# A change to a kernel

A Trainium2 kernel in Tile for eight cores. Each change is traced through the code before it is run; then its result is given, and at the end why.

## The reference

~~~python
import jax, jax.numpy as jnp
from jax import lax
import numpy as np
D_MODEL = 1024
BATCH = 1
SEQ = 512
DEPTH = 2
GRID_W = 64
CTX_LEN = 256
N_HEADS = 16
HEAD_DIM = D_MODEL // N_HEADS
NA_ROWS = 8
NA_COLS = 16
CONV_WIDTH = 3
FFN_HIDDEN = -(-8 * D_MODEL // (3 * 256)) * 256
EPS = 1e-6
NEG_INF = -1e30
kernel_name = "hybrid_conv_natten_prefix_dit"
def _rms_norm(x, g):
    xf = x.astype(jnp.float32)
    y = xf * lax.rsqrt(jnp.mean(xf * xf, axis=-1, keepdims=True) + EPS)
    return (y * g.astype(jnp.float32)).astype(x.dtype)
def _modulate(h, shift, scale):
    return h * (1 + scale) + shift
def _swiglu(h, w_in, w_out):
    gate, up = jnp.split(h @ w_in, 2, axis=-1)
    return (jax.nn.silu(gate) * up) @ w_out
def _short_conv_mixer(h, w_in, conv_w, w_out):
    b_gate, c_gate, u = jnp.split(h @ w_in, 3, axis=-1)
    z = c_gate * u
    n = z.shape[1]
    pad = CONV_WIDTH // 2
    zp = jnp.pad(z, ((0, 0), (pad, pad), (0, 0)))
    zc = sum(conv_w[j] * zp[:, j:j + n] for j in range(CONV_WIDTH))
    return (b_gate * zc) @ w_out
def _qkv_heads(h, w_qkv, g_q, g_k):
    q, k, v = jnp.split(h @ w_qkv, 3, axis=-1)
    shp = h.shape[:-1] + (N_HEADS, HEAD_DIM)
    return _rms_norm(q.reshape(shp), g_q), _rms_norm(k.reshape(shp), g_k), v.reshape(shp)
def _neighbourhood_attention(h, hc, w_qkv, g_q, g_k, rpb, w_out, with_ctx_out):
    bsz, n, _ = h.shape
    rows = n // GRID_W
    kh = min(NA_ROWS, rows)
    scale = HEAD_DIM ** -0.5
    q, k, v = _qkv_heads(h, w_qkv, g_q, g_k)
    qc, kc, vc = _qkv_heads(hc, w_qkv, g_q, g_k)
    q_g = q.reshape(bsz, rows, GRID_W, N_HEADS, HEAD_DIM)
    k_g = k.reshape(bsz, rows, GRID_W, N_HEADS, HEAD_DIM)
    v_g = v.reshape(bsz, rows, GRID_W, N_HEADS, HEAD_DIM)
    col = jnp.arange(GRID_W)
    col_start = jnp.clip(col - NA_COLS // 2, 0, GRID_W - NA_COLS)
    col_ok = (col[None, :] >= col_start[:, None]) & (col[None, :] < col_start[:, None] + NA_COLS)
    dc = jnp.clip(col[None, :] - col[:, None] + NA_COLS - 1, 0, 2 * NA_COLS - 2)
    def row_block(r):
        r_start = jnp.clip(r - kh // 2, 0, rows - kh)
        q_r = lax.dynamic_index_in_dim(q_g, r, axis=1, keepdims=False)
        k_r = lax.dynamic_slice_in_dim(k_g, r_start, kh, axis=1)
        v_r = lax.dynamic_slice_in_dim(v_g, r_start, kh, axis=1)
        dr = r_start + jnp.arange(kh) - r + NA_ROWS - 1
        bias = rpb[:, dr][:, :, dc].astype(jnp.float32)
        bias = jnp.where(col_ok[None, None], bias, NEG_INF).transpose(0, 2, 1, 3)
        s_win = jnp.einsum('bqhd,brkhd->bhqrk', q_r, k_r,
                           preferred_element_type=jnp.float32) * scale + bias[None]
        s_ctx = jnp.einsum('bqhd,bchd->bhqc', q_r, kc,
                           preferred_element_type=jnp.float32) * scale
        s = jnp.concatenate([s_win.reshape(bsz, N_HEADS, GRID_W, kh * GRID_W), s_ctx], axis=-1)
        p = jax.nn.softmax(s, axis=-1).astype(v.dtype)
        p_win = p[..., :kh * GRID_W].reshape(bsz, N_HEADS, GRID_W, kh, GRID_W)
        p_ctx = p[..., kh * GRID_W:]
        return (jnp.einsum('bhqrk,brkhd->bqhd', p_win, v_r)
                + jnp.einsum('bhqc,bchd->bqhd', p_ctx, vc))
    o = lax.map(row_block, jnp.arange(rows))
    o = jnp.moveaxis(o, 0, 1).reshape(bsz, n, D_MODEL)
    y = o @ w_out
    if not with_ctx_out:
        return y, None
    sc = jnp.einsum('bqhd,bkhd->bhqk', qc, kc, preferred_element_type=jnp.float32) * scale
    pc = jax.nn.softmax(sc, axis=-1).astype(vc.dtype)
    oc = jnp.einsum('bhqk,bkhd->bqhd', pc, vc).reshape(bsz, hc.shape[1], D_MODEL)
    return y, oc @ w_out
def setup_float32(seed: int = 0) -> dict:
    key = jax.random.key(0)
    ks = jax.random.split(key, 18)
    D = D_MODEL
    n_conv = (DEPTH + 1) // 2
    n_attn = DEPTH // 2
    def nrm(k, shape):
        return jax.random.normal(k, shape, jnp.float32)
    def lin(k, shape, fan_in, gain=1.0):
        return nrm(k, shape) * (gain * fan_in ** -0.5)
    def norm_gain(k, shape):
        return 1.0 + 0.05 * nrm(k, shape)
    return {
        "x": nrm(ks[0], (BATCH, SEQ, D)),
        "c": nrm(ks[1], (BATCH, D)),
        "ctx": nrm(ks[2], (BATCH, CTX_LEN, D)),
        "c_ctx": nrm(ks[3], (D,)),
        "w_ada": lin(ks[4], (DEPTH, D, 6 * D), D, 0.5),
        "b_ada": 0.02 * nrm(ks[5], (DEPTH, 6 * D)),
        "norm_mix": norm_gain(ks[6], (DEPTH, D)),
        "norm_ffn": norm_gain(ks[7], (DEPTH, D)),
        "conv_w_in": lin(ks[8], (n_conv, D, 3 * D), D),
        "conv_w": lin(ks[9], (n_conv, CONV_WIDTH, D), CONV_WIDTH),
        "conv_w_out": lin(ks[10], (n_conv, D, D), D),
        "attn_w_qkv": lin(ks[11], (n_attn, D, 3 * D), D),
        "attn_q_norm": norm_gain(ks[12], (n_attn, HEAD_DIM)),
        "attn_k_norm": norm_gain(ks[13], (n_attn, HEAD_DIM)),
        "attn_rpb": 0.02 * nrm(ks[14], (n_attn, N_HEADS, 2 * NA_ROWS - 1, 2 * NA_COLS - 1)),
        "attn_w_out": lin(ks[15], (n_attn, D, D), D),
        "ffn_w_in": lin(ks[16], (DEPTH, D, 2 * FFN_HIDDEN), D),
        "ffn_w_out": lin(ks[17], (DEPTH, FFN_HIDDEN, D), FFN_HIDDEN),
    }
def reference_float32(x, c, ctx, c_ctx, w_ada, b_ada, norm_mix, norm_ffn,
              conv_w_in, conv_w, conv_w_out,
              attn_w_qkv, attn_q_norm, attn_k_norm, attn_rpb, attn_w_out,
              ffn_w_in, ffn_w_out):
    for i in range(DEPTH):
        update_ctx = i < DEPTH - 1
        j = i // 2
        mod = jax.nn.silu(c) @ w_ada[i] + b_ada[i]
        mod_c = jax.nn.silu(c_ctx) @ w_ada[i] + b_ada[i]
        sh1, sc1, g1, sh2, sc2, g2 = jnp.split(mod[:, None, :], 6, axis=-1)
        sh1c, sc1c, g1c, sh2c, sc2c, g2c = jnp.split(mod_c, 6, axis=-1)
        h = _modulate(_rms_norm(x, norm_mix[i]), sh1, sc1)
        hc = _modulate(_rms_norm(ctx, norm_mix[i]), sh1c, sc1c)
        if i % 2 == 0:
            y = _short_conv_mixer(h, conv_w_in[j], conv_w[j], conv_w_out[j])
            yc = _short_conv_mixer(hc, conv_w_in[j], conv_w[j], conv_w_out[j]) if update_ctx else None
        else:
            y, yc = _neighbourhood_attention(h, hc, attn_w_qkv[j], attn_q_norm[j], attn_k_norm[j],
                                             attn_rpb[j], attn_w_out[j], update_ctx)
        x = x + g1 * y
        x = x + g2 * _swiglu(_modulate(_rms_norm(x, norm_ffn[i]), sh2, sc2), ffn_w_in[i], ffn_w_out[i])
        if update_ctx:
            ctx = ctx + g1c * yc
            ctx = ctx + g2c * _swiglu(_modulate(_rms_norm(ctx, norm_ffn[i]), sh2c, sc2c),
                                      ffn_w_in[i], ffn_w_out[i])
    return x
_drawn_inputs = setup_float32
def setup_float32(seed=0):
    import zlib
    import numpy as np
    out = dict(_drawn_inputs(seed))
    spreads = {}
    factors = {'ctx': 2.89, 'norm_ffn': 2.809, 'attn_q_norm': 8.0, 'attn_k_norm': 8.0, 'attn_rpb': 200.0}
    for name, (base, spread) in spreads.items():
        noise = np.random.default_rng([zlib.crc32(name.encode()), seed]).standard_normal(out[name].shape)
        drawn = base * np.exp(spread * noise) if base else spread * noise
        out[name] = __import__('jax').numpy.asarray(drawn.astype(out[name].dtype))
    for name, factor in factors.items():
        out[name] = (out[name] * factor).astype(out[name].dtype)
    return out
def setup_inputs():
    return {k: jnp.asarray(v).astype(jnp.bfloat16) for k, v in setup_float32(0).items()}
def reference(**inputs):
    out = reference_float32(**{k: v.astype(jnp.float32) for k, v in inputs.items()})
    return jax.tree.map(lambda v: v.astype(jnp.bfloat16), out)
~~~

## The kernel

This version passes the check below. Parts that the changes do not touch are left out, as marked.

~~~python
from concourse import mybir
import concourse.bass as bass
from concourse.masks import make_identity
AF = mybir.ActivationFunctionType
ALU = mybir.AluOpType
AX = mybir.AxisListType
BF = mybir.dt.bfloat16
F32 = mybir.dt.float32
ALL = ("core_a", "core_b", "hbm")
GROUPS = [list(range(8))]
EPS = 1e-6
NEG = -1e30
D = 1024
HID = 2816
HS = HID // 8
def input_shard_spec():
    return {
        "c": (None, ALL),
        "c_ctx": (ALL,),
        "w_ada": (None, ALL, None),
        "conv_w": (None, None, ALL),
        "conv_w_out": (None, None, ALL),
        "attn_rpb": (None, ALL, None, None),
        "attn_w_out": (None, None, ALL),
        "ffn_w_out": (None, ALL, None),
    }
def kernel(tc, ins, outs):
# ... lines 28 to 30 left out
    with ExitStack() as es:
        sb = es.enter_context(tc.sbuf_pool(name="sb", bufs=1))
        wk = es.enter_context(tc.sbuf_pool(name="wk", bufs=2))
        pp = es.enter_context(tc.psum_pool(name="pp", bufs=6))
        pa = es.enter_context(tc.psum_pool(name="pa", bufs=2))
        def big():
            return pp.tile([128, 512], F32, name="mm")
        def aux(dt=F32):
            return pa.tile([128, 512 if dt == F32 else 1024], dt, name="aux" if dt == F32 else "auxb", tag="aux")
        def pers(shape, dt, name, tag=None):
            return sb.tile(shape, dt, name=name, tag=tag or name)
        ET = mybir.EngineType
# ... lines 43 to 45 left out
        CH = ["A", "B", "C"]
        PW = 262
# ... lines 48 to 55 left out
        oall = {"B": zall["A"], "C": zall["B"]}
        h3all = {"B": h1all["A"], "C": h1all["B"]}
        rs1 = {"B": rs0["A"], "C": rs0["B"]}
        fin = {"B": zall["C"], "C": rs0["C"]}
# ... lines 60 to 63 left out
        def send(dst, src, **kw):
            s = cc.sems[semi[0]]
            semi[0] += 1
            inc = cc.remote_dma_broadcast_einops(dst, src, remote_sem=s, **kw)
            cc.wait_inc(s, inc, acquire=[dst])
        AG = "R p f -> S p R f"
        A2A = "R p S f -> S p R f"
        SYNC = mybir.DependencyInfo(mybir.DependencyClass.Sync, mybir.DependencyReason.DATA)
        gate_on = [None]
        def gate(ins):
            gate_on[0] = ins
        def load(dst, src):
            i = nc.sync.dma_start(out=dst, in_=src)
            if gate_on[0] is not None:
                tc.add_manual_dep(i.ins, gate_on[0].ins.name, SYNC, reason="dma pacing")
                gate_on[0] = None
            return i
# ... lines 81 to 84 left out
        xtok = pers([96, 1024], BF, "xtok")
        wci = pers([128, 8, 3, 128], BF, "wci")
        xown = pers([128, 6, 128], BF, "xown")
        wco = pers([128, 8, 128], BF, "wco")
# ... lines 89 to 97 left out
        def load_wada(l, qs):
            for q in qs:
                load(wada[l][:, 1024 * q:1024 * q + 1024], ins["w_ada"][l, :, 1024 * q:1024 * q + 1024])
        def load_wco(q):
            load(wco[:, 4 * q:4 * q + 4], ins["conv_w_out"][0, 512 * q:512 * q + 512].rearrange("(k p) c -> p k c", p=128))
        def load_wci(j):
            for q in range(2):
                load(wci[:, 4 * q:4 * q + 4, j, :],
                     ins["conv_w_in"][0, 512 * q:512 * q + 512, bass.ds(pid_sp * 128 + j * 1024, 128)].rearrange("(k p) c -> p k c", p=128))
        load_wada(0, (0,))
# ... lines 108 to 117 left out
        def load_wfi(l, qs):
            if len(wfi) <= l:
                wfi.append(pers([128, 8, 2, HS], BF, "wfi%d" % l, tag="wfi"))
            for q in qs:
                for g in range(2):
                    load(wfi[l][:, 2 * q:2 * q + 2, g, :],
                         ins["ffn_w_in"][l, 256 * q:256 * q + 256, bass.ds(pid_sp * HS + g * HID, HS)].rearrange("(k p) c -> p k c", p=128))
        def load_wfo(l):
            wo = pers([128, 3, D], BF, "wfo%d" % l, tag="wfo")
            for k in range(2):
                load(wo[:, k, :], ins["ffn_w_out"][l, 128 * k:128 * k + 128, :])
            load(wo[0:96, 2, :], ins["ffn_w_out"][l, 256:352, :])
            wfo.append(wo)
        ident = pers([128, 128], BF, "ident")
        make_identity(nc, ident[:])
        identf = pers([128, 128], F32, "identf")
        ones = pers([128, 128], BF, "ones")
        nc.vector.memset(ones[:], 1.0)
        epst = pers([128, 1], F32, "epst")
        nc.vector.memset(epst[:], EPS)
        mhalf = pers([128, 4], F32, "mhalf")
        nc.vector.memset(mhalf[:], -0.5)
        bd = pers([128, 128], BF, "bd")
        sc = pers([128, 2], BF, "silc")
        ce = pers([128, 2], F32, "ce")
# ... lines 143 to 147 left out
        def ada(l, blocks):
            ps = aux()
            for i, b in enumerate(blocks):
                nc.tensor.matmul(ps[:, 2 * i:2 * i + 2], wada[l][:, 128 * b:128 * b + 128], sc[:], start=True, stop=True)
            return ps
        ss = pers([96, 2], F32, "ss")
        jk1 = wk.tile([96, 512], BF, name="jk1", bufs=1)
        jk2 = wk.tile([96, 512], BF, name="jk2", bufs=1)
        nc.scalar.activation(jk1[:], xtok[:, 0:512], AF.Square, accum_out=ss[:, 0:1])
        nc.vector.scalar_tensor_tensor(out=jk2[:], in0=xtok[:, 512:1024], scalar=1.0, in1=xtok[:, 512:1024], op0=ALU.mult, op1=ALU.mult, accum_out=ss[:, 1:2])
        sst = pers([96, 1], F32, "sst")
        nc.vector.tensor_add(sst[:], ss[:, 0:1], ss[:, 1:2])
# ... lines 160 to 163 left out
        ps = ada(0, range(16))
# ... lines 165 to 168 left out
        nc.vector.tensor_scalar_mul(dgx[:], ident[0:96, 0:96], rst[:])
        ptx = [big() for _ in range(2)]
        for k in range(8):
            nc.tensor.matmul(ptx[k // 4][:, 96 * (k % 4):96 * (k % 4) + 96], xtok[:, 128 * k:128 * k + 128], dgx[:], start=True, stop=True)
        xs = pers([128, 3, 8, 32], BF, "xs")
        ptv = [p_[:, 0:384].rearrange("p (k c) -> p k c", c=96) for p_ in ptx]
# ... lines 175 to 177 left out
        def send_x(t):
            send(xall[CH[t]].rearrange("p r k c -> p r (k c)"), xs[:, t].rearrange("p k c -> p (k c)"), repeat=AG)
# ... lines 180 to 182 left out
        PB = pers([128, 128], F32, "PB")
        nc.vector.tensor_copy(PB[:], psb[:, 0:128])
        def warm(n, src=None):
            w_ = aux()
            for _ in range(n):
                nc.tensor.matmul(w_[:], ones[:], src if src is not None else wci[:].rearrange("p k j c -> p (k j c)")[:, 0:512], start=True, stop=True)
        warm(5, wada[0][:, 0:512])
        mod0 = pers([128, 16, 2], F32, "mod0")
        nc.vector.tensor_reduce(out=mod0[:].rearrange("p b c -> p (b c)"), in_=modr0[:].rearrange("p r f -> p f r"), axis=AX.X, op=ALU.add)
        nc.vector.tensor_add(mod0[:], mod0[:], PB[:, 0:16].unsqueeze(2).to_broadcast([128, 16, 2]))
        sA = pers([128, 8, 2], F32, "sA")
        nc.vector.scalar_tensor_tensor(out=sA[:], in0=mod0[:, 8:16, :], scalar=1.0, in1=PB[:, 96:104].unsqueeze(2).to_broadcast([128, 8, 2]), op0=ALU.add, op1=ALU.mult)
        for k in range(8):
            src = ptv[k // 4][:, k % 4, 32:96].rearrange("p (t c) -> p t c", c=32)
            if k < 4:
                nc.vector.tensor_scalar(out=xs[:, 1:3, k, :], in0=src, scalar1=sA[:, k, 0:1], scalar2=mod0[:, k, 0:1], op0=ALU.mult, op1=ALU.add)
            else:
                gx = nc.scalar.activation(xs[:, 1:3, k, :], src, AF.Identity, bias=mod0[:, k, 0:1], scale=sA[:, k, 0:1])
# ... lines 201 to 207 left out
        for k in range(8):
            if k % 3 == 2:
                nc.scalar.activation(xa[:, :, k, :], xa[:, :, k, :], AF.Identity, bias=mod0[:, k, 1:2], scale=sA[:, k, 1:2])
            else:
                nc.vector.tensor_scalar(out=xa[:, :, k, :], in0=xa[:, :, k, :], scalar1=sA[:, k, 1:2], scalar2=mod0[:, k, 1:2], op0=ALU.mult, op1=ALU.add)
        J = pers([31, 55], BF, "J")
        nc.gpsimd.memset(J[:], 0.0)
# ... lines 215 to 219 left out
        def keep_ge(ap, n, step, base, cm):
            nc.gpsimd.affine_select(out=ap, in_=ap, pattern=[[step, n]], compare_op=ALU.is_ge, fill=NEG, base=base, channel_multiplier=cm)
# ... lines 222 to 227 left out
        def tok_rc(ap):
            return ap.rearrange("p (r c) -> p r c", c=32)
        def tok_cr(ap):
            return ap.rearrange("p (c r) -> p r c", r=8)
# ... lines 232 to 236 left out
        def zview(ch, s):
            if ch == "A":
                return zt["A"][:, s:s + 256].rearrange("p (r c) -> p r c", c=32)
            o = 32 if ch == "C" else 0
            return zt["X"][:, s:s + 512].rearrange("p (r c) -> p r c", c=64)[:, :, o:o + 32]
        def conv_mm(ch, j):
            p_ = big()
            for k in range(8):
                nc.tensor.matmul(p_[:, 0:256], wci[:, k, j, :], xall[ch][:, :, k, :], start=(k == 0), stop=(k == 7))
            return p_
        def conv_cu(ch):
            pu = conv_mm(ch, 2)
            u = wk.tile([128, 256], F32, name="u")
            nc.scalar.copy(u[:], pu[:, 0:256])
            pc = conv_mm(ch, 1)
            nc.vector.tensor_mul(zview(ch, 1), tok_rc(pc[:, 0:256]), tok_rc(u[:]))
        def conv_b(ch):
            a = wk.tile([128, 256], F32, name="za")
            nc.scalar.mul(tok_rc(a[:]), zview(ch, 1), cw[:, 1:2])
            a2 = wk.tile([128, 256], F32, name="za2")
            nc.vector.scalar_tensor_tensor(out=tok_rc(a2[:]), in0=zview(ch, 0), scalar=cw[:, 0:1], in1=tok_rc(a[:]), op0=ALU.mult, op1=ALU.add)
            a3 = wk.tile([128, 256], F32, name="za3")
            nc.vector.scalar_tensor_tensor(out=tok_rc(a3[:]), in0=zview(ch, 2), scalar=cw[:, 2:3], in1=tok_rc(a2[:]), op0=ALU.mult, op1=ALU.add)
            pb = conv_mm(ch, 0)
            zs = pers([128, 256], BF, "zs" + ch)
# ... lines 262 to 270 left out
        def norm_a(x1, s_ap, sh_ap, nm):
            pay = pers([128, PW], BF, "pay" + nm)
            sq = wk.tile([128, 256], BF, name="sq")
            nc.scalar.activation(sq[:], x1, AF.Square)
            nc.vector.tensor_scalar_mul(pay[:, 0:256], x1, s_ap)
            nc.vector.tensor_copy(pay[:, 256:257], sh_ap)
            nc.vector.memset(pay[:, 257:258], 0.0)
            return pay, sq
        def norm_b(ps_, dst, after=None):
            pay, sq = ps_
            ps = aux()
            for t in range(2):
                nc.tensor.matmul(ps[:, t:t + 1], sq[:, 128 * t:128 * t + 128], ones[:, 0:1], start=True, stop=True)
            nc.vector.tensor_copy(pay[:, 258:260], ps[:, 0:2])
            g_ = nc.vector.tensor_sub(pay[:, 260:262], ps[:, 0:2], pay[:, 258:260])
            send(dst[:], pay[:], repeat=AG)
            if after:
                gate(g_)
                after()
        def rn_a(all_):
            ms = wk.tile([128, 2], F32, name="ms")
            nc.vector.tensor_reduce(out=ms[:], in_=all_[:, :, 258:262].rearrange("p r (l t) -> p t r l", l=2), axis=AX.XY, op=ALU.add)
            ms2 = wk.tile([128, 2], F32, name="ms2")
            nc.vector.tensor_scalar(out=ms2[:], in0=ms[:], scalar1=1.0 / D, scalar2=EPS, op0=ALU.mult, op1=ALU.add)
            r_ = wk.tile([128, 2], F32, name="r_")
            nc.gpsimd.tensor_tensor(out=r_[:], in0=ms2[:], in1=mhalf[:, 0:2], op=ALU.pow)
            return r_
        def rn_d(r_):
            dd = wk.tile([128, 256], BF, name="dd")
            for t in range(2):
                nc.vector.tensor_scalar_mul(dd[:, 128 * t:128 * t + 128], ident[:], r_[:, t:t + 1])
            return dd
        def rn_b(dd):
            ps = aux()
            nc.tensor.matmul(ps[:, 0:256], ones[:], dd[:], start=True, stop=True)
            rb = wk.tile([128, 256], F32, name="rb")
            nc.scalar.copy(rb[:], ps[:, 0:256])
            return rb
        def own_mod(recv, l, j0, nj):
            m = pers([128, nj, 2], F32, "om%d_%d" % (l, j0))
            nc.vector.tensor_reduce(out=m[:].rearrange("p b c -> p (b c)"), in_=recv[:].rearrange("p r f -> p f r"), axis=AX.X, op=ALU.add)
            n_ = min(nj, 6)
            nc.vector.tensor_add(m[:, 0:n_], m[:, 0:n_], PBo[:, 6 * l + j0:6 * l + j0 + n_].unsqueeze(2).to_broadcast([128, n_, 2]))
            if nj > 6:
                nc.vector.tensor_add(m[:, 6:7], m[:, 6:7], PBo[:, 5:6].unsqueeze(2).to_broadcast([128, 1, 2]))
            return m
        def scaled(m_ap, g_ap, nm):
            s = pers([128, 2], F32, nm)
            nc.vector.scalar_tensor_tensor(out=s[:], in0=m_ap, scalar=1.0, in1=g_ap.to_broadcast([128, 2]), op0=ALU.add, op1=ALU.mult)
            return s
        ada_ps = {}
        def ada_mm(srcs, i0, nm):
            if nm not in ada_ps:
                ada_ps[nm] = aux()
            for i, (w_, b) in enumerate(srcs):
                nc.tensor.matmul(ada_ps[nm][:, 2 * (i0 + i):2 * (i0 + i) + 2], w_[:, 128 * b:128 * b + 128], sc[:], start=True, stop=True)
        def ada_fin(nj, dst, nm):
            mp = pers([128, 8, nj, 2], F32, "mpo" + nm)
            g_ = nc.vector.tensor_copy(mp[:], ada_ps[nm][:, 0:16 * nj].rearrange("p (j s c) -> p s j c", j=nj, s=8))
            send(dst[:], mp[:].rearrange("p s j c -> p s (j c)"), rearrange=A2A)
            return g_
# ... lines 332 to 334 left out
        PC = pers([128, 35], F32, "PC")
# ... lines 336 to 355 left out
        def residual_x():
            pt = aux(BF)
            for t in range(4):
                nc.tensor.transpose(pt[:, 128 * t:128 * t + 128], xown[:, 2 + t, :], ident[:])
            for i, ch in enumerate("BC"):
                nc.scalar.copy(tok_cr(xT[ch][:]), pt[:, 0:512].rearrange("p (r c) -> p r c", c=64)[:, :, 32 * i:32 * i + 32])
        x1 = {}
        def conv_out(ch):
            who = 1 if ch == "A" else 0
            ps = big()
            for k in range(8):
                nc.tensor.matmul(ps[:, 0:256], wco[:, k, :], zall[ch][:, k, :], start=(k == 0), stop=(k == 7))
            x1[ch] = pers([128, 256], F32, "x1" + ch)
            nc.vector.scalar_tensor_tensor(out=x1[ch][:], in0=ps[:, 0:256], scalar=om0[:, 0, who:who + 1], in1=xT[ch][:], op0=ALU.mult, op1=ALU.add)
            return norm_a(x1[ch][:], s2_0[:, who:who + 1], om0[:, 1, who:who + 1], "1" + ch)
        Rb = pers([31, 30], BF, "Rb")
        gG = pers([128, 1], F32, "gG")
        U = pers([16, 40, 30], BF, "U")
        TB = pers([16, 15, 2, 80], BF, "TB")
        SEG = {}
        tb_ops = []
        def u_mm(g):
            d0, nd = ((0, 16), (16, 16), (32, 8))[g]
            pu = big()
            for i in range(nd):
                d = d0 + i - 8
                s0 = 31 - d
                nc.tensor.matmul(pu[0:16, 30 * i:30 * i + 30], J[:, s0:s0 + 16], Rb[:], start=True, stop=True)
            nc.scalar.copy(U[:, d0:d0 + nd, :].rearrange("p d f -> p (d f)"), pu[0:16, 0:30 * nd])
        o = 0
# ... lines 386 to 391 left out
        def tb(n):
            for _ in range(n):
                d, w, M, h, o = tb_ops.pop(0)
                uin = U[:, d + 8:d + 8 + w, :].rearrange("p w (h a) -> p h a w", h=2)
                nc.gpsimd.tensor_tensor(out=TB[:, :, h, o:o + w], in0=uin[:, h], in1=M.unsqueeze(1).to_broadcast([16, 15, w]), op=ALU.add)
        wada.append(pers([128, 6144], BF, "wada1", tag="wada"))
        def load_w1a():
            load(w5[:], ins["w_ada"][0, :, 5120:6144])
            load_wada(1, range(6))
# ... lines 401 to 404 left out
        residual_x()
        norm_b(nA, h1all["A"], lambda: (load_wfi(0, (2, 3)), load_wfo(0)))
        u_mm(2)
        warm(2)
        nB = conv_out("B")
        nc.vector.memset(bd[:], 0.0)
        nc.vector.memset(bd[0:64, 0:64], 1.0)
        nc.vector.memset(bd[64:128, 64:128], 1.0)
        nc.vector.tensor_copy(identf[:], ident[:])
        nc.vector.scalar_tensor_tensor(out=gG[:], in0=PC[:, 30:31], scalar=0.125, in1=PC[:, 31:32], op0=ALU.mult, op1=ALU.mult)
        nC = conv_out("C")
        norm_b(nB, h1all["B"], lambda: load_w1a())
        nc.scalar.preload_act_table_set("silu_and_others")
        wqkv = pers([128, 8, 3, 128], BF, "wqkv", tag="wqkv")
        wao = pers([128, 8, 128], BF, "wao", tag="wao")
        def load_wqkv():
            for j in (1, 2, 0):
                for q in range(2):
                    load(wqkv[:, 4 * q:4 * q + 4, j, :],
                         ins["attn_w_qkv"][0, 512 * q:512 * q + 512, bass.ds(pid_sp * 128 + j * 1024, 128)].rearrange("(k p) c -> p k c", p=128))
        def load_wao():
            for q in range(2):
                load(wao[:, 4 * q:4 * q + 4], ins["attn_w_out"][0, 512 * q:512 * q + 512].rearrange("(k p) c -> p k c", p=128))
        KT = ((0, 128), (128, 128), (256, 96))
        def ffn(l, all_, dst, hooks, rb=None, late=False, out_phase=None):
            def hook(n):
                for f in hooks.get(n, ()):
                    f()
            hid = wk.tile([128, 3, 256], BF, name="hid", bufs=2)
            if rb is None:
                r_ = rn_a(all_)
            else:
                rb = rb()
            for m, (o, n) in enumerate(KT):
                pg, pu = big(), big()
                for ks in ((range(4), range(4, 6), range(6, 8)) if late and m == 0 else (range(8),)):
                    for p_, g in ((pg, 0), (pu, 1)):
                        for k in ks:
                            nc.tensor.matmul(p_[0:n, 0:257], wfi[l][:, k, g, o:o + n], all_[:, k, 0:257], start=(k == 0), stop=(k == 7))
                if rb is None:
                    rb = rn_b(rn_d(r_))
                bg = wk.tile([128, 2], F32, name="bg", bufs=4)
                nc.vector.tensor_copy(bg[0:n, 0:1], pg[0:n, 256:257])
                tg = wk.tile([128, 256], F32, name="tg")
                nc.vector.tensor_mul(tg[0:n, :], pg[0:n, 0:256], rb[0:n, :])
                sg = wk.tile([128, 256], F32, name="sg")
                nc.scalar.activation(sg[0:n, :], tg[0:n, :], AF.Silu, bias=bg[0:n, 0:1])
                nc.vector.tensor_copy(bg[0:n, 1:2], pu[0:n, 256:257])
                tu = wk.tile([128, 256], F32, name="tu")
                nc.vector.tensor_mul(tu[0:n, :], pu[0:n, 0:256], rb[0:n, :])
                nc.vector.scalar_tensor_tensor(out=hid[0:n, m, :], in0=tu[0:n, :], scalar=bg[0:n, 1:2], in1=sg[0:n, :], op0=ALU.add, op1=ALU.mult)
                hook("m%d" % m)
            if out_phase:
                return out_phase(hid)
            part = wk.tile([128, 8, 256], BF, name="part", bufs=2)
            pso = {}
            def o_mm(mp, mm, ks):
                if mp not in pso:
                    pso[mp] = big()
                m = 2 * mp + mm
                for k in ks:
                    n = KT[k][1]
                    nc.tensor.matmul(pso[mp][:, 256 * mm:256 * mm + 256], wfo[l][0:n, k, 128 * m:128 * m + 128], hid[0:n, k, :], start=(k == 0), stop=(k == 2))
            def o_ev(mp):
                eng = nc.scalar.copy if mp % 2 == 0 else nc.vector.tensor_copy
                return eng(part[:, 2 * mp:2 * mp + 2, :].rearrange("p a f -> p (a f)"), pso[mp][:])
            for mp in range(4):
                o_mm(mp, 0, (0, 1))
# ... lines 473 to 480 left out
            gate_on[0] = None
        def ffn_sum(rs, g_ap, xin, xout):
            ps = big()
            for r in range(8):
                nc.tensor.matmul(ps[:, 0:256], ident[:], rs[:, r, :], start=(r == 0), stop=(r == 7))
            nc.vector.scalar_tensor_tensor(out=xout, in0=ps[:, 0:256], scalar=g_ap, in1=xin, op0=ALU.mult, op1=ALU.add)
        x2 = {c: pers([128, 256], F32, "x2" + c) for c in CH}
        m1 = {}
        nrm = {}
        def sum2_a(ch):
            who = 1 if ch == "A" else 0
            ffn_sum(rs0[ch], m1["om"][:, 6, who:who + 1], x1[ch][:], x2[ch][:])
            nrm["2" + ch] = norm_a(x2[ch][:], m1["s1"][:, who:who + 1], m1["om"][:, 0, who:who + 1], "2" + ch)
        def sum2_b(ch):
            norm_b(nrm["2" + ch], h2all[ch], load_ffn1 if ch == "C" else None)
        def load_ffn1():
            load_wfi(1, range(4))
            load_wfo(1)
        def mods1():
            om = m1["om"] = own_mod(modr2, 1, 0, 7)
            m1["s1"] = scaled(om[:, 1, :], PBo[:, 13:14], "s1_1")
            m1["s2"] = scaled(om[:, 4, :], PBo[:, 15:16], "s2_1")
        rn = {}
        def pre_a(nm, all_):
            return lambda: rn.__setitem__(nm, rn_a(all_))
        def pre_d(nm):
            return lambda: rn.__setitem__(nm, rn_d(rn[nm]))
        def pre_b(nm):
            return lambda: rn.__setitem__(nm, rn_b(rn[nm]))
        a1 = [(wada[1], b) for b in range(48)] + [(w5, b) for b in range(8)]
        a1o = list(range(56))
        def ada1(lo, hi):
            return lambda: ada_mm(a1[lo:hi], lo, "1")
        ffn(0, h1all["A"], rs0["A"], {"m0": [lambda: norm_b(nC, h1all["C"]), pre_a("1B", h1all["B"]), lambda: tb(2)],
                                      "m1": [pre_d("1B"), lambda: tb(2)],
                                      "m2": [pre_b("1B"), ada1(48, 56), ada1(0, 8)],
                                      "o0": [ada1(8, 24)], "o1": [ada1(24, 40), lambda: tb(2)], "o2": [ada1(40, 48)], "o3": [lambda: ada_fin(7, modr2, "1")], "end": [load_wqkv]}, late=True)
        ffn(0, h1all["B"], rs0["B"], {"m0": [lambda: tb(2), pre_a("1C", h1all["C"])], "m1": [pre_d("1C"), mods1, lambda: sum2_a("A"), lambda: tb(2)],
                                      "m2": [pre_b("1C"), lambda: sum2_b("A"), lambda: tb(2)], "end": [load_wao]}, rb=lambda: rn["1B"])
        Bias = pers([128, 8, 2, 80], BF, "Bias")
        for r in range(8):
            nc.sync.dma_start(out=Bias[16 * r:16 * r + 16, :, :, :], in_=TB[:, 7 - r:15 - r, :, :])
        ffn(0, h1all["C"], rs0["C"], {"m0": [pre_a("A", h2all["A"])], "m1": [lambda: sum2_a("B"), pre_d("A")], "m2": [lambda: sum2_b("B"), pre_b("A")]}, rb=lambda: rn["1C"])
        nc.scalar.preload_act_table_set("natural_log_exp_and_others")
        qn = pers([128, 512], BF, "qn")
        kn = pers([128, 512], BF, "kn")
        knc = pers([128, 256], BF, "knc")
        vT = pers([128, 512], BF, "vT")
        vTc = pers([128, 256], BF, "vTc")
        OFF = {"A": 0, "B": 0, "C": 256}
        pj = {}
        rbs = {}
        tt = {}
        sqq = {}
        def q_mm(ch, j):
            ps = pj[j] = big()
            for k in range(8):
                nc.tensor.matmul(ps[:, 0:257], wqkv[:, k, j, :], h2all[ch][:, k, 0:257], start=(k == 0), stop=(k == 7))
        def q_t(ch, j):
            ps = pj[j]
            rb = rbs[ch]
            bq = wk.tile([128, 1], F32, name="bq", bufs=6)
            nc.vector.tensor_copy(bq[:], ps[:, 256:257])
            t = wk.tile([128, 256], F32, name="qt", bufs=4)
            nc.vector.tensor_mul(t[:], ps[:, 0:256], rb[:])
            if j == 2:
                dst = vTc[:] if ch == "A" else vT[:, OFF[ch]:OFF[ch] + 256]
                nc.vector.tensor_scalar_add(dst, t[:], bq[:])
                return
            sq = wk.tile([128, 256], BF, name="sqq", bufs=3)
            nc.scalar.activation(sq[:], t[:], AF.Square, bias=bq[:])
            tt[j] = (t, bq, sq)
            if j == 0:
                tt["q2"] = wk.tile([128, 256], F32, name="qt2", bufs=1)
                nc.vector.tensor_scalar(out=tt["q2"][:], in0=t[:], scalar1=bq[:], scalar2=gG[:, 0:1], op0=ALU.add, op1=ALU.mult)
        rqs = {}
        def q_n1(ch, j):
            p2 = aux()
            nc.tensor.matmul(p2[:, 0:256], bd[:], tt[j][2][:], start=True, stop=True)
            ln = wk.tile([128, 256], F32, name="ln")
            nc.scalar.activation(ln[:], p2[:, 0:256], AF.Ln, bias=epst[:], scale=1.0 / 64)
            rq = rqs[j] = wk.tile([128, 256], F32, name="rq")
            nc.scalar.activation(rq[:], ln[:], AF.Exp, scale=-0.5)
        def q_n2(ch, j):
            off = OFF[ch]
            t, bq, _ = tt[j]
            r_ = rqs[j]
            if j == 1:
                dst = knc[:] if ch == "A" else kn[:, off:off + 256]
                nc.vector.scalar_tensor_tensor(out=dst, in0=t[:], scalar=bq[:], in1=r_[:], op0=ALU.add, op1=ALU.mult)
            else:
                nc.vector.tensor_mul(qn[:, off:off + 256].rearrange("p (j r c) -> p j r c", j=2, r=8),
                                     tt["q2"][:].rearrange("p (j c r) -> p j r c", j=2, r=8), r_[:].rearrange("p (j c r) -> p j r c", j=2, r=8))
        V = pers([128, 7, 128], BF, "V")
        BLK = ((0, 64), (64, 128), (192, 128), (320, 128), (448, 64))
        def v_blk(bs):
            pt = aux(BF)
            for i, b in enumerate(bs):
                o, n = BLK[b] if b < 5 else (128 * (b - 5), 128)
                nc.tensor.transpose(pt[0:n, 128 * i:128 * i + 128], (vT if b < 5 else vTc)[:, o:o + n], ident[:])
            for i, b in enumerate(bs):
                n = BLK[b][1] if b < 5 else 128
                nc.vector.tensor_copy(V[0:n, b, :], pt[0:n, 128 * i:128 * i + 128])
        opay = {c: pers([128, 256], BF, "opay" + c) for c in "BC"}
        st = {}
        def att_s(j, h):
            hs = slice(64 * h, 64 * h + 64)
            ps = big()
            off = 0
            offs = []
            lq = qn[hs, 128 * j:128 * j + 128]
            nc.tensor.matmul(ps[:, 0:256], lq, knc[hs, :], start=True, stop=True)
            offs = [(0, 128, 5), (128, 128, 6)]
            off = 256
            for bi in ((1, 0) if j == 0 else (0, 1)):
                b = j + bi
                c0, n = BLK[b]
                so, sw = SEG[("0ii3"[j], bi)]
                nc.tensor.matmul(ps[:, off:off + n], lq, kn[hs, c0:c0 + n], start=True, stop=False)
                nc.tensor.matmul(ps[:, off:off + n], ident[:], Bias[:, :, h, so:so + sw].rearrange("p r w -> p w r"), start=False, stop=True)
                offs.append((off, n, b))
                off += n
            nm = wk.tile([128, 1], F32, name="nm", bufs=4)
            nc.vector.tensor_reduce(out=nm[:], in_=ps[:, 0:off], axis=AX.X, op=ALU.max, negate=True)
            st[j, h] = (ps, nm, offs, off)
        def att_e(j, h):
            ps, nm, offs, nt = st[j, h]
            P = wk.tile([128, 512], BF, name="P", bufs=4)
            sm = wk.tile([128, 1], F32, name="sm", bufs=4)
            nc.scalar.activation(P[:, 0:nt], ps[:, 0:nt], AF.Exp, bias=nm[:], accum_out=sm[:])
            st[j, h] = (P, sm, offs)
        def att_t(j, h, eng=0):
            P, sm, offs = st[j, h]
            pT = pp.tile([128, 1024], BF, name="pT", tag="mm")
            for i, (o, n, b) in enumerate(offs):
                nc.tensor.transpose(pT[0:n, 128 * i:128 * i + 128], P[:, o:o + n], ident[:])
            PT = wk.tile([128, 512], BF, name="PT", bufs=3)
            cp = nc.vector.tensor_copy if eng else nc.scalar.copy
            if offs[3][1] == 128:
                cp(PT[:], pT[:, 0:512])
            else:
                cp(PT[:, 0:384], pT[:, 0:384])
                cp(PT[0:64, 384:512], pT[0:64, 384:512])
            st[j, h] = (PT, sm, offs)
        po = {}
        def att_o(j, h):
            hs = slice(64 * h, 64 * h + 64)
            PT, sm, offs = st[j, h]
            if h == 0:
                po[j] = (big(), wk.tile([128, 128], BF, name="ob"))
            pq, ob = po[j]
            for i, (o, n, b) in enumerate(offs):
                nc.tensor.matmul(pq[:, hs], PT[0:n, 128 * i:128 * i + 128], V[0:n, b, hs], start=(i == 0), stop=(i == 3))
            rc = wk.tile([128, 1], F32, name="rc", bufs=4)
            nc.vector.reciprocal(rc[:], sm[:])
            nc.vector.tensor_scalar_mul(ob[:, hs], pq[:, hs], rc[:])
        def att_f(j):
            ob = po[j][1]
            pf = aux(BF)
            nc.tensor.transpose(pf[:, 0:128], ob[:], ident[:])
            c = "BC"[j // 2]
            nc.vector.tensor_copy(opay[c][:, 128 * (j % 2):128 * (j % 2) + 128].rearrange("p (c r) -> p r c", r=8),
                                  pf[:, 0:128].rearrange("p (r c) -> p r c", c=16))
            if j % 2 == 1:
                send(oall[c][:], opay[c][:], repeat=AG)
        rbs["A"] = rn["A"]
        q_mm("A", 1)
        q_mm("A", 2)
        q_t("A", 1)
        pre_a("B", h2all["B"])()
        q_t("A", 2)
        q_mm("B", 1)
        q_n1("A", 1)
        pre_d("B")()
        q_mm("B", 0)
        rbs["B"] = rn_b(rn["B"])
        q_n2("A", 1)
        q_t("B", 1)
        sum2_a("C")
        q_mm("B", 2)
        q_n1("B", 1)
        sum2_b("C")
        q_t("B", 0)
        warm(3)
        v_blk((5, 6))
        q_n1("B", 0)
        q_t("B", 2)
        q_n2("B", 1)
        warm(2)
        v_blk((0, 1))
        q_n2("B", 0)
        pre_a("C", h2all["C"])()
        q_mm("C", 1)
        att_s(0, 0)
        att_e(0, 0)
        pre_d("C")()
        att_s(0, 1)
        rbs["C"] = rn_b(rn["C"])
        att_e(0, 1)
        q_mm("C", 2)
        q_t("C", 1)
        q_n1("C", 1)
        att_t(0, 0)
        q_t("C", 2)
        q_mm("C", 0)
        q_n2("C", 1)
        att_t(0, 1)
        att_o(0, 0)
        q_t("C", 0)
        att_s(1, 0)
        att_e(1, 0)
        att_o(0, 1)
        q_n1("C", 0)
        att_s(1, 1)
        v_blk((2, 3, 4))
        att_e(1, 1)
        q_n2("C", 0)
        att_f(0)
        x3 = {}
        def attn_out(c):
            ps = big()
            for k in range(8):
                nc.tensor.matmul(ps[:, 0:256], wao[:, k, :], oall[c][:, k, :], start=(k == 0), stop=(k == 7))
            x3[c] = pers([128, 256], F32, "x3" + c)
            nc.vector.scalar_tensor_tensor(out=x3[c][:], in0=ps[:, 0:256], scalar=m1["om"][:, 2, 0:1], in1=x2[c][:], op0=ALU.mult, op1=ALU.add)
            nrm["3" + c] = norm_a(x3[c][:], m1["s2"][:, 0:1], m1["om"][:, 3, 0:1], "3" + c)
        order = [(j, h) for j in range(1, 4) for h in range(2)]
        n_it = len(order)
        for i in range(n_it + 2):
            if i + 2 < n_it:
                att_s(*order[i + 2])
            if i < n_it:
                warm(1)
                att_t(*order[i], eng=(i % 3 == 2))
            if i + 2 < n_it:
                att_e(*order[i + 2])
            if i == 5:
                attn_out("B")
            if 1 <= i <= n_it:
                att_o(*order[i - 1])
            if i == n_it:
                norm_b(nrm["3B"], h3all["B"])
            if i in (3, 5, 7):
                att_f(order[i - 2][0])
        warm(10)
        nc.scalar.preload_act_table_set("silu_and_others")
        x4 = {c: pers([128, 256], F32, "x4" + c) for c in "BC"}
        og = out[0].rearrange("(r c) d -> c r d", c=64)
        def fin_a(c):
            ffn_sum(rs1[c], m1["om"][:, 5, 0:1], x3[c][:], x4[c][:])
        def fin_b(c):
            i = "BC".index(c)
            pt = aux()
            for t in range(2):
                nc.tensor.transpose(pt[:, 128 * t:128 * t + 128], x4[c][:, 128 * t:128 * t + 128], identf[:])
            fp = pers([128, 2, 128], BF, "fp" + c)
            nc.vector.tensor_copy(fp[:].rearrange("p t f -> p (t f)"), pt[:, 0:256])
            fv = fin[c][:].rearrange("p r f -> p (r f)").rearrange("p (t r f) -> p t r f", t=2, r=8)
            send(fv, fp[:], repeat="R p t f -> S p t R f")
            for t in range(2):
                for hf in range(2):
                    eng = nc.sync if t == 0 or c == "B" else nc.scalar
                    eng.dma_start(out=og[32 * i + 16 * t + 8 * hf:32 * i + 16 * t + 8 * hf + 8], in_=fv[64 * hf:64 * hf + 64, t].rearrange("p r f -> p (r f)"))
        xtr = pers([128, 2, 128], F32, "xtr")
        grow = pers([128, 128], F32, "grow")
        def tail_prep():
            onesf = wk.tile([128, 128], F32, name="onesf", bufs=1)
            nc.gpsimd.memset(onesf[:], 1.0)
            dgf = wk.tile([128, 128], F32, name="dgf", bufs=1)
            nc.vector.tensor_scalar_mul(dgf[:], identf[:], m1["om"][:, 5, 0:1])
            pt = aux()
            for t in range(2):
                nc.tensor.transpose(pt[:, 128 * t:128 * t + 128], x3["C"][:, 128 * t:128 * t + 128], identf[:])
            nc.tensor.matmul(pt[:, 256:384], onesf[:], dgf[:], start=True, stop=True)
            nc.vector.tensor_copy(xtr[:].rearrange("p t f -> p (t f)"), pt[:, 0:256])
            nc.vector.tensor_copy(grow[:], pt[:, 256:384])
        def half(t_, t):
            return t_[:].rearrange("p r f -> p (r f)")[:, 1024 * t:1024 * t + 1024].rearrange("p (r f) -> p r f", r=8)
        def out_phase(hid):
            pb = {(t, h): None for t in range(2) for h in range(2)}
            def mm(t, h, ks):
                if pb[t, h] is None:
                    pb[t, h] = big()
                for k in ks:
                    n = KT[k][1]
                    nc.tensor.matmul(pb[t, h][:], hid[0:n, k, 128 * t:128 * t + 128], wfo[1][0:n, k, 512 * h:512 * h + 512], start=(k == 0), stop=(k == 2))
            def ev(t):
                part = pers([128, 8, 128], BF, "tp%d" % t)
                pf = part[:].rearrange("p s f -> p (s f)")
                nc.scalar.copy(pf[:, 0:512], pb[t, 0][:])
                nc.vector.tensor_copy(pf[:, 512:1024], pb[t, 1][:])
                send(half(rs1["C"], t), part[:], rearrange=A2A)
            mm(0, 0, (0, 1))
            mm(0, 1, (0, 1))
            mm(1, 0, (0, 1))
            mm(0, 0, (2,))
            mm(0, 1, (2,))
            ev(0)
            mm(1, 1, (0, 1))
            mm(1, 0, (2,))
            mm(1, 1, (2,))
            ev(1)
            warm(6)
            for t in range(2):
                ps = big()
                rs = half(rs1["C"], t)
                for r in range(8):
                    nc.tensor.matmul(ps[:, 0:128], ident[:], rs[:, r, :], start=(r == 0), stop=(r == 7))
                tm = wk.tile([128, 128], F32, name="tm")
# ... lines 790 to 793 left out
                send(fv, fp[:], repeat=AG)
                for hf, eng in enumerate((nc.sync, nc.scalar)):
                    c0 = 32 + 16 * t + 8 * hf
                    eng.dma_start(out=og[c0:c0 + 8], in_=fv[64 * hf:64 * hf + 64].rearrange("p r f -> p (r f)"))
        ffn(1, h3all["B"], rs1["B"], {"m0": [lambda: attn_out("C")], "m1": [lambda: norm_b(nrm["3C"], h3all["C"])], "m2": [tail_prep],
                                      "o1": [pre_a("3C", h3all["C"])], "o2": [pre_d("3C")], "o3": [pre_b("3C")]})
        ffn(1, h3all["C"], None, rb=lambda: rn["3C"], hooks={"m1": [lambda: fin_a("B")], "m2": [lambda: fin_b("B")]}, out_phase=out_phase)
~~~

## The check

Each version is built for the chip and then run in the instruction-level simulator with its race detector on. The run must end, and the outputs must be finite and agree with the reference within bounds. A version can fail by a data race, a semaphore race, a deadlock, NaN or inf, wrong values, a read of memory that it has not written, or a refusal by the build. The simulator fills memory that was never written with NaN and refuses most reads of bytes that still belong to an earlier tile. Tile gives a tile its slot at its first write; tiles of one tag take their slots in the order in which the code first writes them, while other ready work may be reordered; a deadlock over slots is found when the kernel is built.

## Change 1, to the kernel above

~~~diff
--- before.py
+++ after.py
@@ -532,9 +532,11 @@
         rbs = {}
         tt = {}
         sqq = {}
-        def q_mm(ch, j):
-            ps = pj[j] = big()
-            for k in range(8):
+        def q_mm(ch, j, ks=range(8)):
+            if ks[0] == 0:
+                pj[j] = big()
+            ps = pj[j]
+            for k in ks:
                 nc.tensor.matmul(ps[:, 0:257], wqkv[:, k, j, :], h2all[ch][:, k, 0:257], start=(k == 0), stop=(k == 7))
         def q_t(ch, j):
             ps = pj[j]
@@ -550,9 +552,10 @@
             sq = wk.tile([128, 256], BF, name="sqq", bufs=3)
             nc.scalar.activation(sq[:], t[:], AF.Square, bias=bq[:])
             tt[j] = (t, bq, sq)
-            if j == 0:
-                tt["q2"] = wk.tile([128, 256], F32, name="qt2", bufs=1)
-                nc.vector.tensor_scalar(out=tt["q2"][:], in0=t[:], scalar1=bq[:], scalar2=gG[:, 0:1], op0=ALU.add, op1=ALU.mult)
+        def q_q2():
+            t, bq, _ = tt[0]
+            tt["q2"] = wk.tile([128, 256], F32, name="qt2", bufs=1)
+            nc.vector.tensor_scalar(out=tt["q2"][:], in0=t[:], scalar1=bq[:], scalar2=gG[:, 0:1], op0=ALU.add, op1=ALU.mult)
         rqs = {}
         def q_n1(ch, j):
             p2 = aux()
@@ -583,9 +586,11 @@
                 nc.vector.tensor_copy(V[0:n, b, :], pt[0:n, 128 * i:128 * i + 128])
         opay = {c: pers([128, 256], BF, "opay" + c) for c in "BC"}
         st = {}
-        def att_s(j, h):
+        def att_s(j, h, w=0):
             hs = slice(64 * h, 64 * h + 64)
             ps = big()
+            for _ in range(w):
+                nc.tensor.matmul(ps[:], ones[:], wci[:].rearrange("p k j c -> p (k j c)")[:, 0:512], start=True, stop=True)
             off = 0
             offs = []
             lq = qn[hs, 128 * j:128 * j + 128]
@@ -649,53 +654,56 @@
         q_t("A", 1)
         pre_a("B", h2all["B"])()
         q_t("A", 2)
+        pre_d("B")()
         q_mm("B", 1)
+        q_mm("B", 0, range(4))
+        rbs["B"] = rn_b(rn["B"])
         q_n1("A", 1)
-        pre_d("B")()
-        q_mm("B", 0)
-        rbs["B"] = rn_b(rn["B"])
-        q_n2("A", 1)
         q_t("B", 1)
         sum2_a("C")
-        q_mm("B", 2)
+        q_mm("B", 0, range(4, 8))
+        q_n2("A", 1)
         q_n1("B", 1)
+        q_t("B", 0)
+        q_mm("B", 2, range(4))
         sum2_b("C")
-        q_t("B", 0)
-        warm(3)
+        q_mm("B", 2, range(4, 8))
+        q_q2()
+        q_n2("B", 1)
         v_blk((5, 6))
         q_n1("B", 0)
         q_t("B", 2)
-        q_n2("B", 1)
-        warm(2)
+        q_n2("B", 0)
         v_blk((0, 1))
-        q_n2("B", 0)
         pre_a("C", h2all["C"])()
+        att_s(0, 0, w=2)
+        att_e(0, 0)
+        att_s(0, 1)
+        pre_d("C")()
         q_mm("C", 1)
-        att_s(0, 0)
-        att_e(0, 0)
-        pre_d("C")()
-        att_s(0, 1)
+        att_e(0, 1)
+        q_mm("C", 2, range(4))
         rbs["C"] = rn_b(rn["C"])
-        att_e(0, 1)
-        q_mm("C", 2)
+        q_mm("C", 2, range(4, 8))
         q_t("C", 1)
-        q_n1("C", 1)
-        att_t(0, 0)
+        att_t(0, 0, eng=1)
         q_t("C", 2)
         q_mm("C", 0)
+        q_n1("C", 1)
+        q_t("C", 0)
+        att_t(0, 1, eng=1)
+        v_blk((2, 3, 4))
         q_n2("C", 1)
-        att_t(0, 1)
         att_o(0, 0)
-        q_t("C", 0)
-        att_s(1, 0)
-        att_e(1, 0)
         att_o(0, 1)
         q_n1("C", 0)
-        att_s(1, 1)
-        v_blk((2, 3, 4))
+        q_q2()
+        att_s(1, 0, w=2)
+        att_e(1, 0)
+        att_f(0)
+        q_n2("C", 0)
+        att_s(1, 1, w=1)
         att_e(1, 1)
-        q_n2("C", 0)
-        att_f(0)
         x3 = {}
         def attn_out(c):
             ps = big()
@@ -708,20 +716,17 @@
         n_it = len(order)
         for i in range(n_it + 2):
             if i + 2 < n_it:
-                att_s(*order[i + 2])
+                att_s(*order[i + 2], w=1)
             if i < n_it:
-                warm(1)
-                att_t(*order[i], eng=(i % 3 == 2))
+                att_t(*order[i], eng=i % 2)
             if i + 2 < n_it:
                 att_e(*order[i + 2])
-            if i == 5:
-                attn_out("B")
             if 1 <= i <= n_it:
                 att_o(*order[i - 1])
-            if i == n_it:
-                norm_b(nrm["3B"], h3all["B"])
             if i in (3, 5, 7):
                 att_f(order[i - 2][0])
+        attn_out("B")
+        norm_b(nrm["3B"], h3all["B"])
         warm(10)
         nc.scalar.preload_act_table_set("silu_and_others")
         x4 = {c: pers([128, 256], F32, "x4" + c) for c in "BC"}
~~~

### Trace

1. Hunks in order.
 - `q_mm` gains `ks`. It takes a new `mm` bank only when `ks[0] == 0`, otherwise it reuses `pj[j]`.
 - The `qt2` write leaves `q_t` and becomes `q_q2()`, which reads `tt[0]`.
 - `att_s` gains `w` filler matmuls into its own `ps`, reading `ones` and `wci`.
 - The projection and attention calls are reordered. They touch `tt`, `rqs`, `pj`, the tags `qt`, `bq`, `sqq`, `ln`, `rq`, `rb`, `mm` and `aux`, and the tiles `kn`, `knc`, `qn`, `V`.
 - In the loop, `att_s` gets `w=1`, `warm(1)` goes, and `eng` becomes `i % 2`. `attn_out("B")` and `norm_b(nrm["3B"], ...)` move behind the loop.

2. Does the split `q_mm` break an accumulation group? `q_mm("B", 0, range(4))` issues k=0 with start and k=1..3. Later `range(4, 8)` reuses `pj[0]` for k=4..7, with stop at 7. Between the halves come `rn_b` (tag `aux`), `q_n1("A", 1)` (tag `aux`) and `sum2_a("C")` (its own `big()`). Each is a separate tile, and PSUM tiles are padded to a bank. The Trainium skill's PSUM page says that a first-flag matmul clears written bits only over its own bank and quadrants, so the partial sum in `pj[0]` survives. The same holds for `pj[2]` of B and of C. `q_t("B", 0)` comes after the second half, `q_t("B", 2)` after its second half, and `q_t("C", 2)` likewise. Closed.

3. Do the filler matmuls spoil the scores? They write `ps[:]`, 512 columns, one bank, start=True. Then `nc.tensor.matmul(ps[:, 0:256], lq, knc[hs, :], start=True, stop=True)` overwrites 0:256 and clears the bank's bits. Each window block starts with start=True and then adds the bias with start=False on the same columns. Columns beyond `off` are not read, as `att_e` reads `ps[:, 0:nt]`. `wci` has its own tag and is already the operand of `warm`. Closed.

4. Do slots run out in the new order?
 - `qt` (4 slots), first writes A1, A2, B1, B0, B2, C1, C2, C0. The fifth, B2, needs A1's, whose printed reader `Square` is long past. C2 can take B0's, last read in `q_q2()` above it. C0 can take B1's, last read in `q_n2("B", 1)` above it.
 - `rq` (2 slots): A1, B1, B0, C1, C0. B0 needs A1's, read by `q_n2("A", 1)` earlier; C1 needs B1's, read by `q_n2("B", 1)`; C0 needs B0's, read by `q_n2("B", 0)`.
 - `qt2` (1 slot): C's write follows `q_n2("B", 0)`.
 - `mm` (6 slots): A1, A2, B1, B0, the sum, B2; then scores (0,0) takes a slot freed by `q_t("A", ...)`, and every later tile has its predecessors' readers above it.
 
 No cycle shows.

5. `tt` and `rqs` are Python dictionaries keyed by `j` alone, not by chunk. So which entry does each `q_n2` find? The new calls for j=1 are:
 - `q_t("A", 1)` sets `tt[1]` = (t of A, bq of A, sq of A).
 - `q_n1("A", 1)` reads `tt[1][2]`, still A's, and sets `rqs[1]` to A's inverse norm.
 - `q_t("B", 1)` runs `tt[j] = (t, bq, sq)`, so `tt[1]` is now B's.
 - `sum2_a("C")`, `q_mm("B", 0, range(4, 8))`.
 - `q_n2("A", 1)`: `t, bq, _ = tt[j]` yields B's t and bq; `r_ = rqs[j]` yields A's.

 Before the change `q_n2("A", 1)` stood directly above `q_t("B", 1)`, so the entry was still A's. Now it is one step too late.

6. What lands in memory? With ch = "A", `dst = knc[:]`, and `scalar_tensor_tensor(out=dst, in0=t[:], scalar=bq[:], in1=r_[:], ...)` stores (t_B + bq_B) * rq_A. `knc` should hold the normalised keys of the 256 context tokens; it holds the raw keys of grid chunk B scaled by the norms of the context keys. All those bytes are written and live: B's `qt` is the third of four slots and is read again only by `q_n2("B", 1)`. So there is no unwritten read, race or refusal, and the values are finite.

7. Is `knc` repaired later? Nothing else printed writes it: `q_n2` writes `knc` only for ch "A", and it is called once so. Every `att_s` reads `knc[hs, :]` for scores 0:256. `V` blocks 5 and 6 still hold the true context values from `vTc`. So each query weighs context values by scores against the wrong keys.

8. Is the error large enough? The query and key gains are multiplied by 8 each in the setup, so the logits are sharply spread and softmax picks few entries. 256 of the columns of each query are context columns, with 128 in its window. Keys belonging to unrelated tokens choose different values, and the result passes through `wao`, the gate and the second FFN into the output. That is far beyond rounding.

9. Other dictionary reads, for the same doubt:
 - `q_n1("B", 1)` and `q_n2("B", 1)` come before `q_t("C", 1)`.
 - `q_q2()` for B follows `q_t("B", 0)` and precedes `q_t("C", 0)`; `q_n2("B", 0)` also precedes it.
 - `q_n1("C", 1)` follows `q_t("C", 1)`, and `rqs[1]` is C's at `q_n2("C", 1)`; `rqs[0]` is C's at `q_n2("C", 0)`.
 
 Only the A entry is misread.

10. Data order in the attention. `att_s(1, 0)` reads `kn` columns 64:192 and 192:320, and `q_n2("C", 1)` stands above it. `v_blk((2, 3, 4))` follows `q_t("C", 2)`. `att_f(0)` follows both `att_o(0, ·)`. In the loop `att_f(order[i - 2][0])` gives 1, 2, 3 at i = 3, 5, 7, each after both heads' `att_o`. `attn_out("B")` after the loop reads `oall["B"]`, sent at i=3. `norm_b` for 3B follows it and precedes `ffn(1, h3all["B"], ...)`. Closed.

11. Weighing. One fault was found, fixed by the Python trace on every schedule: the context keys are built from chunk B's projection. The other new accesses close. The left-out lines of `conv_b`, `ffn` and `out_phase` do not touch `tt` as far as the printed calls need. The forecast is a run that ends, with finite outputs that miss the reference.

Verdict before the run: it gives wrong values (chance of passing: 3 in 100).

### Result

The version gave wrong values.

~~~text
AssertionError: relative error 2.186742e-01 > 2e-2
assert 0.2186742341111648 < 0.02
~~~

## Trying a fix

Step 5 of the trace found it. The relative error 2.186742e-01 against 2e-2 fits `knc` being built from `tt[1]` of B with `rqs[1]` of A. `q_n2("A", 1)` has to run before `q_t("B", 1)` replaces the entry.

~~~diff
--- before.py
+++ after.py
@@ -660,8 +660,8 @@
         rbs["B"] = rn_b(rn["B"])
         q_n1("A", 1)
+        q_n2("A", 1)
         q_t("B", 1)
         sum2_a("C")
         q_mm("B", 0, range(4, 8))
-        q_n2("A", 1)
         q_n1("B", 1)
         q_t("B", 0)
~~~

With the move, `tt[1]` and `rqs[1]` both belong to A when `knc` is written, and `q_t("B", 1)` replaces the entry afterwards. No tile is added, and A's `qt` and `rq` are released earlier, so slots get no tighter. The split groups, the fillers and the later calls stay as in the change. The remaining risk is a second fault in that new order, hidden by the wrong values; the recount of `mm`, `qt`, `rq` and `sqq` finds none. Chance of passing: 93 in 100.

The patched version passed the check.

The run confirms that restoring the order of the A entry's read cures the fault; the patched version was not run on a chip. One sentence of the try is wrong about `qt`: in change 1 A's `qt` tile of `j` = 1 was last read by the `Square` of `q_t("A", 1)`, since `q_n2("A", 1)` read B's tile, so the patch adds a later reader to A's tile and only A's `rq` is released earlier. That reader still stands above `q_t("B", 2)`, whose tile is the fifth. The patch gives up the later place of `q_n2("A", 1)`, behind `q_t("B", 1)` and `sum2_a("C")`; the change's split groups, fillers and other moves stay. `tt` and `rqs` are still keyed by `j` alone, so keying them by chunk as well is another place to mend.

## Why change 1 failed

The rule that decides is in the code: `tt[j]` and `rqs[j]` are looked up while the kernel is built, by `j` alone, so each `q_n2` must be called before the next chunk replaces an entry it reads. In the first kernel `q_n2("A", 1)` came directly above `q_t("B", 1)`; that order protected `knc`. A chip would be harmed too, since the emitted instruction itself names the wrong operands (chip not run).

The trace in hindsight. Step 5 decided it, with step 6 giving the value stored in `knc`. Recounted: the `qt` order is A1, A2, B1, B0, B2, C1, C2, C0; `att_f` gets 1, 2, 3 at i = 3, 5, 7; A's is the only misread entry. Step 8 left the size of the error to reasoning; the message settles it at about eleven times the limit. The patched version keeps the split `q_mm`, the filler matmuls in `att_s` and the order of the slots' first writes, so in the simulator the doubts of steps 2, 3, 4 and 10 did not show as a failure. Step 11's remark on left-out lines carried no part of the verdict.

To carry over. When calls that share a Python dictionary are reordered, replay the dictionary's writes and reads in the new order and check that each read follows the write it is meant to find and precedes the next write of its key; Tile orders accesses to the tile named, not to the tile meant.
